# A change to a kernel

A Trainium2 kernel in raw Bass. Each change is traced through the code before it is run; then its result is given, and at the end why.

## The inputs

From the reference program:

~~~python
D_MODEL = 1024
BATCH = 1
SEQ = 256
DEPTH = 2
D_MIX = D_MODEL
GLA_HEADS = 4
GLA_DK = 64
GLA_DV = 128
GLA_QK = GLA_HEADS * GLA_DK
GLA_WIDTH = GLA_HEADS * GLA_DV
GLA_LOWRANK = 16
GLA_TAU = 16.0
GLA_CHUNK = 64
SSD_HEADS = 8
SSD_HEADDIM = 64
SSD_WIDTH = SSD_HEADS * SSD_HEADDIM
SSD_GROUPS = 2
SSD_STATE = 64
SSD_BC = SSD_GROUPS * SSD_STATE
SSD_CONV = 4
SSD_CONV_DIM = SSD_WIDTH + 2 * SSD_BC
SSD_CHUNK = 128
D_FF = 3584
N_EXPERTS = 8
TOP_K = 2
EPS = 1e-6
IN_SIZES = (GLA_QK, GLA_QK, GLA_WIDTH, GLA_WIDTH, GLA_LOWRANK,
            SSD_WIDTH, SSD_WIDTH, SSD_BC, SSD_BC, SSD_HEADS)
IN_SPLITS = [int(s) for s in np.cumsum(IN_SIZES)[:-1]]
D_IN_PROJ = int(sum(IN_SIZES))
DEPTH_2 = 1
GRID_W = 64
CTX_LEN = 256
N_MOD = 6
D_HY = 512
HY_ORDER = 2
HY_BANDS = 16
HY_EMB = 1 + 2 * HY_BANDS
HY_FFN = 64
HY_DECAY_TARGET = 1e-2
HY_FAST_PCT = 0.3
HY_SLOW_PCT = 1.5
NA_HEADS = 8
HEAD_DIM = 64
D_NA = NA_HEADS * HEAD_DIM
WIN_ROWS = 8
WIN_COLS = 16
ROPE_THETA = 10000.0
def setup_inputs(seed=0):
    out = dict(first_inputs(seed))
    for name, value in second_inputs(seed + 1).items():
        if name != "x":
            out[name + "_2"] = value
    return out
def setup_inputs(seed=0):
    import zlib
    import numpy as np
    out = dict(_drawn_inputs(seed))
    spreads = {}
    factors = {'gla_norm_w': 3.875,
     'conv_b': 3.036,
     'ssd_norm_w': 3.441,
     'norm1_g_2': 3.35,
     'b_in_2': 2.815,
     'hy_conv_b_2': 3.485,
     'hy_f1_b_2': 4.127,
     'hy_f2_b_2': 3.364,
     'hy_f3_b_2': 3.024,
     'hy_sin_freq_2': 6.095,
     'q_norm_g_2': 8.0,
     'k_norm_g_2': 22.097,
     'na_rpb_2': 64.0,
     'norm2_g_2': 8.0,
     'peer_u_2': 2.783}
    for name, (base, spread) in spreads.items():
        noise = np.random.default_rng([zlib.crc32(name.encode()), seed]).standard_normal(out[name].shape)
        drawn = base * np.exp(spread * noise) if base else spread * noise
        out[name] = jnp.asarray(drawn.astype(out[name].dtype))
    for name, factor in factors.items():
        out[name] = (out[name] * factor).astype(out[name].dtype)
    return out
~~~

## The kernel

This version passes the check below. Parts that the changes do not touch are left out, as marked.

~~~python
import math
from collections import deque
from contextlib import ExitStack
from itertools import chain
import numpy as np
import concourse.bass as bass
from concourse import mybir
ALU = mybir.AluOpType
ACT = mybir.ActivationFunctionType
AX = mybir.AxisListType
F32 = mybir.dt.float32
U32 = mybir.dt.uint32
# ... lines 13 to 15 left out
D = 1024
L = 256
EPS = 1e-6
SLOT = 4096
NSLOT = 5
ARENA = 22848
NHIGH = 6
BIG = -3.0e38
def layout(items):
    at, out = 0, {}
# ... lines 26 to 40 left out
HC, NHC = layout([("C", 512), ("S", 512), ("CI", 512), ("SI", 512), ("dec", 1024), ("ropeC", 256),
# ... lines 42 to 55 left out
        self.sems, self.at, self.counting = sems, {}, True
# ... lines 57 to 62 left out
    def mark(self, inst, name=None):
        inst.then_inc(self.sem, 1)
        self.n[self.name] += 1
        if name is not None:
            self.at[name] = self.now
        return inst
# ... lines 69 to 75 left out
        self.banks, self.emptied = banks, {}
        self.restart()
    def restart(self):
        self.n, self.held, self.bank, self.before = {}, {}, {}, {}
    def place(self, name, among=range(8)):
        n = self.n.get(among, 0)
        i, self.n[among] = among[n % len(among)], n + 1
        self.before[name], self.held[i], self.bank[name] = self.held.get(i), name, self.banks[i]
# ... lines 84 to 88 left out
        self.bufs, self.halves, self.sems = bufs, halves, sems
        self.emptied, self.loaded, self.buf, self.slot, self.half = {}, {}, {}, {}, {}
        self.restart()
    def restart(self):
        self.n, self.order, self.held, self.before = 0, list(range(len(self.bufs))), {}, {}
# ... lines 94 to 96 left out
        self.before[name] = list(dict.fromkeys(self.held[h] for h in halves if h in self.held))
# ... lines 98 to 115 left out
HALF = (4, 5, 6, 7)
# ... lines 117 to 131 left out
def program(nc, T):
    with ExitStack() as ctx:
        def sb(name, n, dt=F32):
            return ctx.enter_context(nc.sbuf_tensor(name, [128, n], dt))[:, :]
        def sem(name):
            return ctx.enter_context(nc.semaphore(name))
        P = Count({s: sem(f"pe_{s}") for s in STAGES})
        V = Count({s: sem(f"dve_{s}") for s in STAGES})
        A = Count({s: sem(f"act_{s}") for s in STAGES})
# ... lines 141 to 144 left out
        xT = sb("xT", 2048).rearrange("p (k t) -> p k t", k=8)
        mods = sb("mods", 4 * 48)
        small = sb("small", 32)
        accb = sb("accb", 1024)
        selb = sb("sel", 1024)
        with ExitStack() as stage:
            hflat = stage.enter_context(nc.sbuf_tensor("h", [128, 2048], F32))[:, :]
            slots = [stage.enter_context(nc.sbuf_tensor(f"ring{i}", [128, SLOT], F32))[:, :] for i in range(NSLOT)]
            arena = stage.enter_context(nc.sbuf_tensor("arena", [128, ARENA], F32))[:, :]
        hflat_r = sb("h_r", 2048, F32R)
        slots_r = [sb(f"ring_r{i}", SLOT, F32R) for i in range(NSLOT)]
        arena_r = sb("arena_r", ARENA, F32R)
        hT = hflat.rearrange("p (k t) -> p k t", k=8)
# ... lines 158 to 161 left out
        psum = ctx.enter_context(nc.psum_tensor("ps", [128, 4096], F32))[:, :]
        ps = Psum([psum[:, 512 * i:512 * i + 512] for i in range(8)])
        in_pv, in_x, in_cs, in_wide, in_sel, in_ms = [(sem(f"{n}_loaded"), 16) for n in
# ... lines 165 to 167 left out
        in_ctx, in_hc = (sem("ctx_loaded"), 16), (sem("hc_loaded"), 16)
        out_stored = (sem("out_stored"), 16)
        def pvc(name, i=0, n=1, rows=128):
            o = PV[name][0] + i
            return pv[0:rows, o:o + n]
# ... lines 173 to 180 left out
        def v4(x, k):
            return x.rearrange("p (k t) -> p k t", k=k)
        class Arena:
            def __init__(self, limit=ARENA):
                self.at, self.limit = 0, limit
            def __call__(self, n):
                a, self.at = self.at, self.at + n
                assert self.at <= self.limit, (self.at, self.limit)
                return arena[:, a:a + n]
        ident, ones, bones = cst("ident"), cst("ones"), cst("bones")
# ... lines 191 to 196 stand in the diff
                self.names = [self.name]
                self.bias, self.outs, self.waste = bias, outs, waste
# ... lines 199 to 244 left out
        def ffn_memory():
            buf, m = Arena(ARENA - 3336), Views()
            def both(n):
                o = buf.at
# ... lines 249 to 255 stand in the diff
            m.h = v4(buf(2048), 8)
            m.hh, m.hl = v4(hflat_r, 8), v4(arena_r[:, at:at + 2048], 8)
# ... lines 258 to 282 left out
        def second_memory():
# ... lines 284 to 304 left out
            m.filt, m.gate = filt, v4(filt, 16)
            m.kp = v4(zs[:, 4 * 258:4 * 258 + 2048], 8)
            m.kcp = v4(fb_, 8)
            m.yna, m.sq = v4(ctx_[:, 0:1024], 4), v4(ctx_[:, 1024:2048], 4)
            m.rr = v4(arena[:, ARENA - NHC:ARENA - NHC + 1024], 4)
            hct = arena[:, ARENA - NHC + 1024:ARENA - NHC + 2048]
            m.tmpb, m.st = hct[:, 0:256], hct[:, 256:264]
            kn_, kc_ = (x.rearrange("p k t -> p (k t)") for x in (m.kn, m.kc))
            m.sc = [kn_[:, 0:512], kn_[:, 512:1024]]
# ... lines 314 to 345 left out
        mx, fm, mo, se2, pr = mixer_memory(), ffn_memory(), moe_memory(), second_memory(), peer_memory()
# ... lines 347 to 372 left out
        def acc(m):
            return ps.banks[m // 2][:, 256 * (m % 2):256 * (m % 2) + 256]
        def half(b, j):
            return b[:, 256 * j:256 * j + 256]
        def sp(e):
            def load(name, src, rows=128):
                base, loaded = ring.place(name)
                for used in ring.free(name):
                    e.wait_ge(*used)
                e.dma_start(base[0:rows, 0:src.shape[1]], src).then_inc(loaded, 16)
# ... lines 383 to 389 left out
            e.dma_start(xT, T["xT"].rearrange("p (k t) -> p k t", k=8)).then_inc(in_x[0], 16)
# ... lines 391 to 426 left out
            e.wait_ge(*P["moe done"])
            e.wait_ge(*V["moe done"])
            e.wait_ge(*A["moe done"])
            n0 = list(ring.bytes)
            with e.If(e.value_load(mo.over, min_val=0, max_val=1)):
                experts(1)
# ... lines 433 to 445 stand in the diff
            load("bias", T["bias"])
            kept = ring.slot["bias"]
            ring.order, ring.n = [(kept + 1 + i) % NSLOT for i in range(NSLOT - 1)], 0
            hidden = list(behind["second"])
# ... lines 450 to 465 left out
            e.dma_start(T["out"].rearrange("(k p) t -> p k t", p=128), xT).then_inc(out_stored[0], 16)
            e.wait_ge(*out_stored)
        def pe(e):
            def bank(name, among=range(8)):
                b = ps.place(name, among)
                if ps.free(name):
                    e.wait_ge(*ps.free(name))
                return b
            def summed(out, pairs):
                for i, (a, b) in enumerate(pairs):
                    last = e.matmul(out, a, b, start=(i == 0), stop=(i == len(pairs) - 1))
                return last
# ... lines 478 to 484 left out
            def three(out, xs, ws, start, stop):
                e.matmul(out, xs[0], ws[0], start=start, stop=False, skip_group_check=True)
                e.matmul(out, xs[0], ws[1], start=False, stop=False, skip_group_check=True)
                return e.matmul(out, xs[1], ws[0], start=False, stop=stop, skip_group_check=True)
            def arrived(name):
                e.wait_ge(*ring.loaded[name])
            def done(name):
                ring.emptied[name] = P.now
            def proj(tile, c0, nch, rhs, name, among=range(8)):
                for m0 in range(0, nch, 2):
                    b = bank((*name, m0 // 2), among)
                    for j in range(2):
# ... lines 497 to 506 stand in the diff
            P.stage("ada")
            e.wait_ge(*in_cs)
            norm(("norm1", 0))
            def mixer(l):
                m = mx
                P.stage(f"mix{l}")
# ... lines 513 to 520 stand in the diff
                done(("w_in", l, "rest"))
                b = bank(("la", l))
                e.wait_ge(*in_wide)
                e.wait_ge(*V["alr", l])
# ... lines 525 to 637 left out
                for n in range(2):
                    arrived(("w_out", l, n))
                    tile = cols_of(("w_out", l, n))
                    for mm in range(4 * n, 4 * n + 4):
                        c = 128 * (mm - 4 * n)
# ... lines 643 to 651 stand in the diff
                    for mm in range(4 * n, 4 * n + 4):
                        c = 128 * (mm - 4 * n)
                        for k in range(4, 8):
# ... lines 655 to 661 stand in the diff
                    bank(("ff", i), (i,))
                def split(*unit):
                    e.wait_ge(*V["low", unit])
                    return fm.high[dense_at[unit] % NHIGH], ring_low[ring.half[unit]]
                def down(f):
                    e.wait_ge(*V["ff low", f, 3])
                    for h in range(2):
                        high, low = (v4(p, 2) for p in split("down", f, h))
                        for j in range(2):
                            acts = fm.acth[f % 2][:, 2 * h + j, :], fm.actl[f % 2][:, 2 * h + j, :]
# ... lines 672 to 679 stand in the diff
                    high, low = (v4(p, 8) for p in split(w, f, j // 2))
                    c = slice(128 * (j % 2), 128 * (j % 2) + 128)
                    for k in range(8):
                        if f == 0 and j == 0 and w == "gate":
                            e.wait_ge(*V["h low", k])
# ... lines 685 to 687 left out
                for f in range(7):
                    for j in range(4):
# ... lines 690 to 692 left out
                        if j % 2:
                            done(("gate", f, j // 2))
# ... lines 695 to 709 stand in the diff
                        b = bank(("htm", t, q))
                        P.mark(turned(b, [hT[:, 4 * q + k, 128 * t:128 * t + 128] for k in range(4)]),
# ... lines 712 to 717 left out
            def experts(turn):
# ... lines 719 to 731 left out
                def split(unit):
                    e.wait_ge(*V["low", unit])
                    return m.high[unit_at[unit] % NHIGH], ring_low[ring.half[unit]]
# ... lines 735 to 744 left out
                def down(i):
                    x, f = divmod(i, 7)
                    if f == 0:
                        for n in range(2):
                            bank(("my", turn, x, n), (3 + n,))
                    e.wait_ge(*V["act low", turn, i])
                    for h in range(2):
                        high, low = (v4(p, 2) for p in split(("md", turn, i, h)))
                        for j in range(2):
                            acts = m.ath[:, 2 * h + j, :], m.atl[:, 2 * h + j, :]
                            for n in range(2):
                                c = slice(512 * n, 512 * n + 512)
                                last = three(ps.banks[3 + n], acts, (high[:, j, c], low[:, j, c]),
                                             f == 0 and h == 0 and j == 0, f == 6 and h == 1 and j == 1)
                        P.mark(last, ("md", turn, i, h))
                        done(("md", turn, i, h))
# ... lines 761 to 770 left out
                for i in range(56):
                    x, f = divmod(i, 7)
                    if f == 0:
                        e.wait_ge(*V["xg low", turn, x])
# ... lines 775 to 787 left out
                down(55)
# ... lines 789 to 798 stand in the diff
            experts(0)
            P.at["moe done"] = P.now
            e.wait_ge(*V["moe done"])
            e.wait_ge(*A["moe done"])
# ... lines 803 to 815 left out
            def piece(c0, i, n, rhs, ready):
                def f():
                    if i == 0:
# ... lines 819 to 828 stand in the diff
                return f
            def piece_tm(i, rhs, ready):
                def f():
                    if i == 0:
# ... lines 833 to 839 stand in the diff
                    if i == 3:
# ... lines 841 to 848 left out
            for i, (wname, rows) in enumerate((("f1w", 33), ("f2w", 64), ("f3w", 64))):
# ... lines 850 to 852 left out
                src = hcc("feats", rows=33) if i == 0 else m.ha[0:64, :]
# ... lines 854 to 930 left out
            for i, (h, t) in enumerate(its):
                b = bank(("turn", i))
                e.wait_ge(*V["scaled", i])
# ... lines 934 to 964 left out
            def query(h, quarters=range(4)):
                tile = cols_of(("w_pq", h // 2))
# ... lines 967 to 976 stand in the diff
# ... lines 977 to 1001 left out
            for t in range(2):
                for q in range(2):
                    bank(("peer", t, q), (2 * t + q,))
                for n in range(32):
# ... lines 1006 to 1012 left out
                    for j in range(4):
                        rows = row_buffer(4 * g + j)[0]
                        for c in range(8):
                            last = e.matmul(ps.banks[2 * t + c // 4][:, 128 * (c % 4):128 * (c % 4) + 128],
                                            rows[:, 1024 + 128 * c:1152 + 128 * c], m.diag[g % 2][:, j, :],
                                            start=(n == 0 and j == 0 and c % 4 == 0), stop=(n == 31 and j == 3),
                                            skip_group_check=True)
# ... lines 1020 to 1022 left out
        def dve(e):
            def v(inst, name=None):
                V.mark(inst, name)
                e.wait_ge(*V.now)
            def emptied(name):
                ps.emptied[name] = V.now
# ... lines 1029 to 1051 stand in the diff
                    if name == ("norm2", 0) and k:
                        h_low(k - 1)
                if name == ("norm2", 0):
                    h_low(7)
            def h_low(k):
                e.wait_ge(*A["h high", k])
                v(e.scalar_tensor_tensor(fm.hl[:, k, :], fm.h[:, k, :], mod[0][:, 24 + k:25 + k],
                                         fm.hh[:, k, :].bitcast(F32), ALU.add, ALU.subtract), ("h low", k))
            def dense_low(*unit):
# ... lines 1061 to 1068 stand in the diff
                    tile = v4(ring.buf[name], n)
                    e.wait_ge(*ring.loaded[name])
                    e.wait_ge(*A[t.ready])
# ... lines 1072 to 1078 left out
            def some(pieces, n):
# ... lines 1080 to 1088 stand in the diff
                m = mx
                V.stage(f"mix{l}")
                hidden = chain.from_iterable(ada(t) for t in behind[f"mix{l}"])
                b = taken(("alr", l))
                v(e.tensor_copy(m.alr[0:16, :], b[0:16, 0:256]), ("alr", l))
# ... lines 1094 to 1194 left out
                for n in range(3):
# ... lines 1196 to 1198 left out
                    for h in range(4):
                        r = slice(64 * (h % 2), 64 * (h % 2) + 64)
                        at = 256 * (h // 2) + 128 * (h % 2)
                        src = b[r, at:at + 128]
# ... lines 1203 to 1219 left out
                for g in range(2):
                    r = slice(64 * g, 64 * g + 64)
# ... lines 1222 to 1232 stand in the diff
                for c in range(4):
                    b = taken(("y", l, c))
                    v(e.scalar_tensor_tensor(m.yT[:, c, :], m.xc[:, c, :], pvc(f"d_skip{l}", c), b[:, 0:256],
# ... lines 1236 to 1258 stand in the diff
                        dense_low("down", f - 1, 1)
                    if f > 1:
                        e.wait_ge(*P["down", f - 2])
                    for j in range(4):
# ... lines 1263 to 1267 left out
                        e.wait_ge(*A["ff high", f, j])
                        v(e.tensor_tensor(fm.actl[f % 2][:, j, :], fm.sil[:, j, :],
                                          fm.acth[f % 2][:, j, :].bitcast(F32), ALU.subtract), ("ff low", f, j))
                        if j % 2 and f < 6:
                            dense_low("gate", f + 1, j // 2)
                            dense_low("up", f + 1, j // 2)
# ... lines 1274 to 1285 stand in the diff
                v(e.tensor_copy(m.lg, taken("router")[:, 0:16]))
# ... lines 1287 to 1462 left out
                      ("conv in", 1) if o == 0 else "hyena done")
# ... lines 1464 to 1472 stand in the diff
                for p in range(2):
                    b = taken(("rope", x, p))
                    two, r2 = xx[:, 2 * p:2 * p + 2, :], m.rr[:, 2 * p:2 * p + 2, :]
                    v(e.tensor_tensor(r2, v4(b, 2), rope[1], ALU.mult))
                    emptied(("rope", x, p))
                    v(e.tensor_tensor(two, two, rope[0], ALU.mult))
                    v(e.tensor_tensor(two, two, r2, ALU.add))
            e.wait_ge(*G["kp zero"])
            for h in range(8):
                r = slice(64 * (h % 2), 64 * (h % 2) + 64)
                v(e.tensor_copy(m.kp[r, h, :], m.kn[r, h // 2, :]), "kp")
# ... lines 1484 to 1497 left out
            def scaled(i):
# ... lines 1499 to 1501 left out
                v(e.tensor_scalar(p_, p_, m.st[:, c3 + 2:c3 + 3], None, ALU.mult), ("scaled", i))
            e.wait_ge(*ring.loaded["bias"])
# ... lines 1504 to 1506 left out
            hidden = chain.from_iterable(ada(t) for t in behind["second"])
# ... lines 1508 to 1525 left out
            for n in range(2):
# ... lines 1527 to 1535 stand in the diff
            def top16(vals, out_v, out_i):
# ... lines 1537 to 1608 left out
        def act(e):
            def a(out, src, func, name=None, **kw):
                A.mark(e.activation(out, src, func, **kw), name)
                e.wait_ge(*A.now)
            def emptied(name):
                ps.emptied[name] = A.now
# ... lines 1615 to 1636 stand in the diff
                if n >= NHIGH:
                    e.wait_ge(*ring.emptied[dense[n - NHIGH]])
                a(fm.high[n % NHIGH], ring.buf[unit], ACT.Copy, ("high", unit))
# ... lines 1640 to 1642 left out
            A.stage("ada")
# ... lines 1644 to 1649 stand in the diff
                e.wait_ge(*V["dt", l])
# ... lines 1651 to 1695 left out
                for p in range(2):
# ... lines 1697 to 1712 stand in the diff
                        dense_high("down", f - 1, 1)
                    if f > 1:
                        e.wait_ge(*P["down", f - 2])
                    for j in range(4):
                        b = taken(("gu", f, j))
                        if f:
                            e.wait_ge(*V["ff low", f - 1, j])
# ... lines 1720 to 1725 left out
                    if f == 0:
                        e.wait_ge(*in_c2)
                        for cond in (cond1, cond2):
# ... lines 1729 to 1734 stand in the diff
                e.wait_ge(*in_c2_again)
# ... lines 1736 to 1743 left out
            def experts(turn):
# ... lines 1745 to 1751 left out
                def high(w, i, h):
# ... lines 1753 to 1755 left out
                    if n >= NHIGH:
                        e.wait_ge(*P[units[n - NHIGH]])
# ... lines 1758 to 1763 left out
                def down(x):
                    e.wait_ge(*P["md", turn, 7 * x + 6, 1])
                    if x:
                        e.wait_ge(*P["mout", turn, x - 1, 3])
                    for n in range(2):
                        a(m.ysb[:, 512 * n:512 * n + 512], ps.bank["my", turn, x, n], ACT.Copy, ("ysb", turn, x))
                        emptied(("my", turn, x, n))
# ... lines 1771 to 1795 left out
                high("md", 55, 0)
# ... lines 1797 to 1814 stand in the diff
            experts(0)
            A.at["moe done"] = A.now
            e.wait_ge(*P["moe done"])
            e.wait_ge(*V["moe done"])
            A.stage("moe2")
            with e.If(e.value_load(mo.over, min_val=0, max_val=1)):
                experts(1)
# ... lines 1822 to 1833 stand in the diff
            def biased(c0, i, dst, col):
# ... lines 1835 to 1847 left out
            pieces += [biased(1536, i, m.qn, 12) for i in range(2)]
# ... lines 1849 to 1856 stand in the diff
                fill()
# ... lines 1858 to 1870 left out
            pieces = [biased(3072 + 512 * n, i, m.gate[:, 4 * n:4 * n + 4, :], 24 + 4 * n)
                      for n in range(4) for i in range(2)]
# ... lines 1873 to 1879 stand in the diff
            for h in range(8):
# ... lines 1881 to 1907 left out
# ... lines 1908 to 1917 stand in the diff
# ... lines 1918 to 1924 left out
            def exp_gates(t, h):
                gate = m.gate[t][:, 16 * h:16 * h + 16]
# ... lines 1927 to 1951 left out
        def pool(e):
            def g(inst, name=None):
                G.mark(inst, name)
                e.wait_ge(*G.now)
# ... lines 1956 to 1962 stand in the diff
# ... lines 1963 to 1965 left out
            e.wait_ge(*V["first done"])
# ... lines 1967 to 1984 left out
        for engine in (sp, pe, dve, act, pool):
# ... lines 1986 to 2087 left out
    r, qc, i, kc = np.arange(4), np.arange(64), np.arange(4), np.arange(64)
    dr = (i[None, :] - r[:, None] + 7)[:, None, :, None]
    dcx = (np.clip(kc[None, :] - qc[:, None], -15, 15) + 15)[None, :, None, :]
    bias = x["na_rpb_2"][0][:, dr, dcx].reshape(8, 2, 128, 256).transpose(2, 1, 0, 3).reshape(128, 4096)
# ... lines 2092 to 2117 left out
        for name, at in (("qk", 0), ("v", 512), ("g", 1024), ("z", 1552), ("xs", 2064)):
# ... lines 2119 to 2121 left out
    ins, T = {}, {}
# ... lines 2123 to 2125 left out
        T[name] = nc.dram_tensor(f"in_{name}", a.shape, mybir.dt.from_np(a.dtype), kind="ExternalInput").ap()
# ... lines 2127 to 2130 left out
~~~

## The check

Each version is built for the chip and then run in the instruction-level simulator with its race detector on. The run must end, and the outputs must be finite and agree with the reference within bounds. A version can fail by a data race, a semaphore race, a deadlock, NaN or inf, wrong values, a read of memory that it has not written, or a refusal by the build. The simulator fills memory that was never written with NaN and refuses most reads of bytes that still belong to an earlier tile. The race detector takes semaphore waits and drains, with what follows from them, as order. Queue order serves between TensorE's matmuls and transposes, except in the row-tile case below; on another engine it does not order a compute instruction's write after an earlier compute instruction's read, whatever the distance. It also counts as data races, when nothing orders them, two engines on one PSUM bank and 32-partition quadrant, reads included; two matmuls from different row tiles of one tiling mode into one bank and quadrant; and two Pool instructions in which different Q7 cores both read or both write the same 16 partitions, the cores being counted from each operand's start partition. A wait on an engine's compute instruction covers its earlier compute instructions. Most reads of SBUF or PSUM bytes last written under another tensor's name are refused, padding included.

## Change 1, to the kernel above

~~~diff
--- before.py
+++ after.py
@@ -191,6 +191,7 @@
         m2 = mods[:, 96:192].rearrange("p (c m) -> p c m", c=2)
         mod = [mods[:, 0:48], mods[:, 48:96], m2[:, 0, :], m2[:, 1, :]]
         scr_end = arena[:, ARENA - 3336:ARENA - 1024]
+        eps, spare = small[:, 26:27], small[:, 27:28]
         class Ada:
             def __init__(self, name, w, n, s, ready, bias, outs, waste):
                 self.name, self.w, self.n, self.s, self.ready = (name, n), w[n], n, s, ready
@@ -249,7 +250,7 @@
                 buf(2 * n)
                 return arena_r[:, o:o + n], arena_r[:, o + n:o + 2 * n]
             buf(NHIGH * 2048)
-            m.high = [arena_r[:, 2048 * i:2048 * i + 2048] for i in range(NHIGH)]
+            m.high = [arena_r[:, 2048 * i:2048 * i + 2048] for i in (2, 3, 4, 5, 0, 1)]
             acts = [both(1024) for _ in range(2)]
             m.acth, m.actl = ([v4(x[i], 4) for x in acts] for i in range(2))
             at = buf.at
@@ -433,13 +434,13 @@
             with e.Else():
                 for s, (at, to) in enumerate(zip(n0, ring.bytes)):
                     e.sem_inc(ring.sems[s], to - at)
+            for n in range(2):
+                load(("w_in2", 512 * n), T["w_in2"][n])
             e.wait_ge(*P["norm done"])
             e.wait_ge(*V["first done"])
             e.wait_ge(*A["norm done"])
             e.dma_start(hc, T["hc"]).then_inc(in_hc[0], 16)
             e.dma_start(se2.ctxT, T["ctxT"].rearrange("(k p) t -> p k t", p=128)).then_inc(in_ctx[0], 16)
-            for n in range(2):
-                load(("w_in2", 512 * n), T["w_in2"][n])
             load("f4", T["f4w"], 64)
             for n in range(2, 8):
                 load(("w_in2", 512 * n), T["w_in2"][n])
@@ -497,10 +498,23 @@
                         c = c0 + 128 * (m0 + j)
                         last = summed(half(b, j), [(tile[:, k, c:c + 128], rhs[:, k, :]) for k in range(8)])
                     P.mark(last, (*name, m0 // 2))
-            def norm(name, n=8):
-                b = bank(name)
-                e.wait_ge(*A[name, "squares"])
-                P.mark(summed(b[:, 0:256], [(ones, sq_of[name][:, k, :]) for k in range(n)]), name)
+            def norm_sum(name, p, among=HALF):
+                if p == 0:
+                    bank(name, among)
+                e.wait_ge(*A[name, "squares", p])
+                for k in (2 * p, 2 * p + 1):
+                    last = e.matmul(ps.bank[name][:, 0:256], ones, sq_of[name][:, k, :], start=(k == 0),
+                                    stop=(k == 7), skip_group_check=True)
+                if p == 3:
+                    P.mark(last, name)
+            def norm(name):
+                for p in range(4):
+                    norm_sum(name, p, range(8))
+            def summed_as(out, pairs, name):
+                for i, (a, b) in enumerate(pairs):
+                    e.wait_ge(*A[name, i])
+                    last = e.matmul(out, a, b, start=(i == 0), stop=(i == len(pairs) - 1))
+                return last
             sq_of = {n: v4(s[:, 0:2048], 8) for n, s in (
                 (("norm1", 0), scr_end), (("norm1", 1), scr_end), (("norm2", 0), scr_end), (("norm2", 1), scr_end),
                 ("final", scr_end), ("norm_x", se2.scr), ("norm_ctx", se2.scr), ("norm_peer", pr.scr))}
@@ -513,8 +527,8 @@
                 arrived(("w_in", l, "rest"))
                 tile = cols_of(("w_in", l, "rest"), 280)
                 b = bank(("alr", l))
-                e.wait_ge(*A["hT", "norm1", l])
-                P.mark(summed(b[0:16, 0:256], [(tile[:, k, 264:280], hT[:, k, :]) for k in range(8)]), ("alr", l))
+                P.mark(summed_as(b[0:16, 0:256], [(tile[:, k, 264:280], hT[:, k, :]) for k in range(8)],
+                                 ("hT", "norm1", l)), ("alr", l))
                 b = bank(("dt", l))
                 P.mark(summed(b[0:8, 0:256], [(tile[:, k, 256:264], hT[:, k, :]) for k in range(8)]), ("dt", l))
                 proj(tile, 0, 2, hT, ("bc", l))
@@ -643,9 +657,10 @@
                         for k in range(4):
                             e.matmul(acc(mm), tile[:, k, c:c + 128], m.merged[:, k, :],
                                      start=(k == 0 and mm % 2 == 0), stop=False, skip_group_check=True)
-                b = bank(("ynorm", l), HALF)
-                e.wait_ge(*A["ysq", l])
-                P.mark(summed(b[:, 0:256], [(ones, m.ysq[:, k, :]) for k in range(4)]), ("ynorm", l))
+                    if n == 0:
+                        b = bank(("ynorm", l), HALF)
+                        e.wait_ge(*A["ysq", l])
+                        P.mark(summed(b[:, 0:256], [(ones, m.ysq[:, k, :]) for k in range(4)]), ("ynorm", l))
                 e.wait_ge(*V["merged", l])
                 for n in range(2):
                     tile = cols_of(("w_out", l, n))
@@ -655,7 +670,10 @@
                             last = e.matmul(acc(mm), tile[:, k, c:c + 128], m.merged[:, k, :], start=False,
                                             stop=(k == 7), skip_group_check=True)
                         P.mark(last, ("mix", l, mm))
+                        if mm % 2 and mm > 1:
+                            norm_sum(("norm2", l), mm // 2 - 1)
                     done(("w_out", l, n))
+                norm_sum(("norm2", l), 3)
             def dense_ffn():
                 P.stage("ffn0")
                 for i in range(4):
@@ -672,8 +690,7 @@
                             for m in range(8):
                                 c = slice(128 * m, 128 * m + 128)
                                 last = three(acc(m), (high[:, j, c], low[:, j, c]), acts,
-                                             f == 0 and h == 0 and j == 0 and m % 2 == 0,
-                                             f == 6 and h == 1 and j == 1)
+                                             f == 0 and h == 0 and j == 0 and m % 2 == 0, False)
                         P.mark(last, ("down", f))
                         done(("down", f, h))
                 def first(w, f, j, out):
@@ -695,15 +712,27 @@
                             done(("up", f, j // 2))
                     if f:
                         down(f - 1)
-                down(6)
+                e.wait_ge(*V["ff low", 6, 3])
+                halves = [[v4(p, 2) for p in split("down", 6, h)] for h in range(2)]
+                for m in range(8):
+                    c = slice(128 * m, 128 * m + 128)
+                    for j in range(4):
+                        high, low = (x[:, j % 2, c] for x in halves[j // 2])
+                        last = three(acc(m), (high, low), (fm.acth[0][:, j, :], fm.actl[0][:, j, :]), False, j == 3)
+                    P.mark(last, ("ff", m))
+                    if m % 2 and m > 1:
+                        norm_sum(("norm1", 1), m // 2 - 1)
+                for h in range(2):
+                    done(("down", 6, h))
+                norm_sum(("norm1", 1), 3)
             def route():
                 m = mo
                 P.stage("moe")
                 b = bank("router")
-                e.wait_ge(*A["hT", "norm2", 1])
                 for t in range(2):
-                    last = summed(b[:, 8 * t:8 * t + 8],
-                                  [(hT[:, k, 128 * t:128 * t + 128], m.rw[:, k, :]) for k in range(8)])
+                    last = summed_as(b[:, 8 * t:8 * t + 8],
+                                     [(hT[:, k, 128 * t:128 * t + 128], m.rw[:, k, :]) for k in range(8)],
+                                     ("hT", "norm2", 1))
                 P.mark(last, "router")
                 for t in range(2):
                     for q in range(2):
@@ -789,10 +818,7 @@
                 combine(7, (0, 1, 2, 3))
             for l in range(2):
                 P.stage(f"norm{l}")
-                if l:
-                    norm(("norm1", l))
                 mixer(l)
-                norm(("norm2", l))
                 if l == 0:
                     dense_ffn()
             route()
@@ -819,10 +845,9 @@
                         arrived(("w_in2", c0))
                     tile = cols_of(("w_in2", c0))
                     b = bank(("p2", c0, i))
-                    e.wait_ge(*A[ready])
                     for j in range(2):
                         c = 128 * (2 * (i % 2) + j)
-                        last = summed(half(b, j), [(tile[:, k, c:c + 128], rhs[:, k, :]) for k in range(8)])
+                        last = summed_as(half(b, j), [(tile[:, k, c:c + 128], rhs[:, k, :]) for k in range(8)], ready)
                     P.mark(last, ("p2", c0, i))
                     if i == n - 1:
                         done(("w_in2", c0))
@@ -833,7 +858,7 @@
                         arrived(("w_in2", 2560))
                     tile = cols_of(("w_in2", 2560))
                     b = bank(("p2", 2560, i))
-                    e.wait_ge(*A[ready])
+                    e.wait_ge(*A[ready, 7])
                     t = i % 2
                     P.mark(summed(b, [(rhs[:, k, 128 * t:128 * t + 128], tile[:, k, :]) for k in range(8)]
                                     + [(ones[0:1, :], pvc("bv", 0, 512, rows=1))]), ("p2", 2560, i))
@@ -967,10 +992,11 @@
                 for i in quarters:
                     if i == 0:
                         arrived(("w_pq", h // 2))
-                        e.wait_ge(*A["hT peer"])
                         bank(("pq", h), ASIDE)
                     c, out = 256 * (h % 2) + 128 * (i // 2), half(ps.bank["pq", h], i // 2)
                     for k in range(4 * (i % 2), 4 * (i % 2) + 4):
+                        if h == 0:
+                            e.wait_ge(*A["hT peer", k])
                         last = e.matmul(out, tile[:, k, c:c + 128], hT[:, k, :], start=(k == 0), stop=(k == 7))
                 if i == 3:
                     P.mark(last, ("pq", h))
@@ -1029,23 +1055,17 @@
             def taken(name):
                 e.wait_ge(*P[name])
                 return ps.bank[name]
-            def rstd(name, src, scale, out):
-                v(e.tensor_scalar(out, src, scale, EPS, ALU.mult, ALU.add))
-                emptied(name)
+            def rstd(name, out):
+                e.wait_ge(*A["root", name])
                 v(e.reciprocal(out, out), ("rstd", name))
             def norm(name, src, g, sc, dst, scratch, first=False):
                 r, gs = scratch[:, 2048:2304], scratch[:, 2304:2312]
-                if name == ("norm2", 0):
-                    dense_low("gate", 0, 0)
-                if not first:
-                    rstd(name, taken(name)[:, 0:256], 1.0 / D, r)
-                if name == ("norm2", 0):
-                    dense_low("up", 0, 0)
-                e.wait_ge(*A["root", name])
                 if sc is None:
                     v(e.tensor_copy(gs, g))
                 else:
                     v(e.scalar_tensor_tensor(gs, sc, 1.0, g, ALU.add, ALU.mult))
+                if not first:
+                    rstd(name, r)
                 for k in range(8):
                     v(e.scalar_tensor_tensor(dst[:, k, :], src[:, k, :], gs[:, k:k + 1], r, ALU.mult, ALU.mult),
                       ("scaled", name, k))
@@ -1061,8 +1081,8 @@
                 e.wait_ge(*A["high", unit])
                 v(e.tensor_tensor(ring_low[ring.half[unit]], ring.buf[unit],
                                   fm.high[dense_at[unit] % NHIGH].bitcast(F32), ALU.subtract), ("low", unit))
-            def residual(src, gate, m):
-                v(e.scalar_tensor_tensor(xT[:, m, :], src, gate[:, m:m + 1], xT[:, m, :], ALU.mult, ALU.add))
+            def residual(src, gate, m, name=None):
+                v(e.scalar_tensor_tensor(xT[:, m, :], src, gate[:, m:m + 1], xT[:, m, :], ALU.mult, ALU.add), name)
             def ada(t):
                 n = 4 // len(t.names)
                 for h, name in enumerate(t.names):
@@ -1080,9 +1100,10 @@
                 for _ in range(n):
                     next(pieces, None)
             V.stage("ada")
+            v(e.memset(eps, EPS), "eps")
             e.wait_ge(*in_pv)
             some(ada(ada0[0]), 4)
-            rstd(("norm1", 0), taken(("norm1", 0))[:, 0:256], 1.0 / D, scr_end[:, 2048:2304])
+            rstd(("norm1", 0), scr_end[:, 2048:2304])
             for t in ada0[1:4]:
                 some(ada(t), 4)
             def mixer(l):
@@ -1222,11 +1243,9 @@
                     v(e.tensor_copy(m.s1[r, 4 * g:4 * g + 4, :],
                                     b[r, 256 * g:256 * g + 256].rearrange("p (h q) -> p h q", h=4)), ("s1", l))
                 emptied(("s1", l))
-                some(hidden, 2)
+                some(hidden, 6)
                 for p in range(2):
-                    b = taken(("onorm", l, p))
-                    rstd(("onorm", l, p), v4(b, 2), 1.0 / 128, m.orr[:, 2 * p:2 * p + 2, :])
-                e.wait_ge(*A["root", ("onorm", l, 1)])
+                    rstd(("onorm", l, p), m.orr[:, 2 * p:2 * p + 2, :])
                 v(e.scalar_tensor_tensor(m.oT, m.oT, pvc(f"gla_norm_w{l}"), m.orr, ALU.mult, ALU.mult))
                 e.wait_ge(*A["g", l])
                 v(e.tensor_tensor(m.merged[:, 0:4, :], m.oT, m.gT, ALU.mult), ("merged o", l))
@@ -1236,23 +1255,24 @@
                                              ALU.mult, ALU.add))
                     emptied(("y", l, c))
                     v(e.tensor_tensor(m.yT[:, c, :], m.yT[:, c, :], m.zT[:, c, :], ALU.mult), ("y", l))
-                rstd(("ynorm", l), taken(("ynorm", l))[:, 0:256], 1.0 / 512, m.rr1)
-                e.wait_ge(*A["root", ("ynorm", l)])
+                some(hidden, 99)
+                rstd(("ynorm", l), m.rr1)
                 for c in range(4):
                     v(e.scalar_tensor_tensor(m.merged[:, 4 + c, :], m.yT[:, c, :], pvc(f"ssd_norm_w{l}", c), m.rr1,
                                              ALU.mult, ALU.mult), ("merged", l))
-                some(hidden, 24)
+                if l == 0:
+                    dense_low("gate", 0, 0)
+                    dense_low("up", 0, 0)
                 for i in range(4):
                     e.wait_ge(*P["mix", l, 2 * i + 1])
                     for mm in (2 * i, 2 * i + 1):
-                        residual(acc(mm), mod[l][:, 16:24], mm)
+                        residual(acc(mm), mod[l][:, 16:24], mm, ("x", "mix", l, i))
                     emptied(("mix", l, i))
-                V.at["x", "mix", l] = V.now
+                    if l == 0 and i < 2:
+                        dense_low(("gate", "up")[i], 0, 1)
             def dense_ffn():
                 V.stage("ffn0")
                 hidden = chain.from_iterable(ada(t) for t in behind["ffn0"])
-                dense_low("gate", 0, 1)
-                dense_low("up", 0, 1)
                 for f in range(7):
                     if f:
                         dense_low("down", f - 1, 0)
@@ -1274,12 +1294,10 @@
                 some(hidden, 99)
                 dense_low("down", 6, 0)
                 dense_low("down", 6, 1)
-                e.wait_ge(*P["down", 6])
                 for m in range(8):
-                    residual(acc(m), mod[0][:, 40:48], m)
-                for i in range(4):
-                    emptied(("ff", i))
-                V.at["x", "ffn"] = V.now
+                    e.wait_ge(*P["ff", m])
+                    residual(acc(m), mod[0][:, 40:48], m, ("x", "ffn", m // 2))
+                    emptied(("ff", m // 2))
             def route():
                 m = mo
                 V.stage("moe")
@@ -1464,9 +1482,7 @@
             rope = [hcc(n).unsqueeze(1).to_broadcast([128, 2, 256]) for n in ("ropeC", "ropeS")]
             for x, xx, g in (("q", m.qn, "qg"), ("k", m.kn, "kg"), ("kc", m.kc, "kg")):
                 for p in range(2):
-                    b = taken(("qknorm", x, p))
-                    rstd(("qknorm", x, p), v4(b, 2), 1.0 / 64, m.rr[:, 2 * p:2 * p + 2, :])
-                e.wait_ge(*A["root", ("qknorm", x, 1)])
+                    rstd(("qknorm", x, p), m.rr[:, 2 * p:2 * p + 2, :])
                 v(e.scalar_tensor_tensor(xx, xx, pvc(g), m.rr, ALU.mult, ALU.mult), ("normed", x))
                 if x == "kc":
                     continue
@@ -1527,9 +1543,8 @@
                 for p in range(2):
                     b = taken(("mix2", n, p))
                     for j in range(2):
-                        residual(half(b, j), mod[2][:, 16:24], 4 * n + 2 * p + j)
+                        residual(half(b, j), mod[2][:, 16:24], 4 * n + 2 * p + j, ("x", "second", 2 * n + p))
                     emptied(("mix2", n, p))
-            V.at["x", "second"] = V.now
             m = pr
             V.stage("peer")
             norm("norm_peer", xT, pvc("norm2_g", 0, 8), mod[2][:, 32:40], hT, m.scr)
@@ -1615,22 +1630,25 @@
             def taken(name):
                 e.wait_ge(*P[name])
                 return ps.bank[name]
-            def root(name, out):
-                e.wait_ge(*V["rstd", name])
-                a(out, out, ACT.Sqrt, ("root", name))
-            def norm(name, src, sh, dst, scratch, done):
-                a(v4(scratch[:, 0:2048], 8), src, ACT.Square, (name, "squares"))
-                if name == ("norm2", 0):
-                    dense_high("gate", 0, 0)
-                    dense_high("up", 0, 0)
-                root(name, scratch[:, 2048:2304])
+            def root(name, src, n, out):
+                e.wait_ge(*P[name])
+                a(out, src, ACT.Sqrt, ("root", name), scale=1.0 / n, bias=eps)
+                emptied(name)
+            def table(func):
+                a(spare, eps, func)
+            def norm(name, src, ready, sh, dst, scratch, done):
+                squares = v4(scratch[:, 0:2048], 8)
+                for p in range(4):
+                    e.wait_ge(*ready(p))
+                    a(squares[:, 2 * p:2 * p + 2, :], src[:, 2 * p:2 * p + 2, :], ACT.Square, (name, "squares", p))
+                root(name, ps.bank[name][:, 0:256], D, scratch[:, 2048:2304])
                 if sh is not None:
                     for k in range(8):
                         e.wait_ge(*V["scaled", name, k])
                         if name == ("norm2", 0):
                             a(fm.hh[:, k, :], dst[:, k, :], ACT.Identity, ("h high", k), bias=sh[:, k:k + 1])
                         else:
-                            a(dst[:, k, :], dst[:, k, :], ACT.Identity, done, bias=sh[:, k:k + 1])
+                            a(dst[:, k, :], dst[:, k, :], ACT.Identity, (done, k), bias=sh[:, k:k + 1])
             def dense_high(*unit):
                 n = dense_at[unit]
                 e.wait_ge(*ring.loaded[unit])
@@ -1644,6 +1662,7 @@
             e.wait_ge(*in_pv)
             e.wait_ge(*in_c)
             a(cond0, cond0, ACT.Silu, "silu c")
+            e.wait_ge(*V["eps"])
             def mixer(l):
                 m = mx
                 A.stage(f"mix{l}")
@@ -1697,16 +1716,19 @@
                     a(m.gT[:, 2 * p:2 * p + 2, :], v4(taken(("g", l, p)), 2), ACT.Silu, ("g", l))
                     emptied(("g", l, p))
                 for p in range(2):
-                    root(("onorm", l, p), m.orr[:, 2 * p:2 * p + 2, :])
+                    root(("onorm", l, p), v4(ps.bank["onorm", l, p], 2), 128, m.orr[:, 2 * p:2 * p + 2, :])
                 e.wait_ge(*V["y", l])
                 a(m.ysq, m.yT, ACT.Square, ("ysq", l))
-                root(("ynorm", l), m.rr1)
+                root(("ynorm", l), ps.bank["ynorm", l][:, 0:256], 512, m.rr1)
+                if l == 0:
+                    for h in range(2):
+                        dense_high("gate", 0, h)
+                        dense_high("up", 0, h)
             def dense_ffn():
                 A.stage("ffn0")
                 for cond, src in ((cond1, T["cond"][1]), (cond2, T["cond"][2])):
                     e.dma_start(cond, src).then_inc(in_c2[0], 16)
-                dense_high("gate", 0, 1)
-                dense_high("up", 0, 1)
+                table(ACT.Silu)
                 for f in range(7):
                     if f:
                         dense_high("down", f - 1, 0)
@@ -1729,6 +1751,7 @@
                             a(cond, cond, ACT.Silu, "silu c2")
                 dense_high("down", 6, 0)
                 dense_high("down", 6, 1)
+                table(ACT.Sqrt)
             def route():
                 m = mo
                 A.stage("moe")
@@ -1797,18 +1820,18 @@
                 high("md", 55, 1)
                 act_high(55)
                 down(7)
+                table(ACT.Sqrt)
             for l in range(2):
                 A.stage(f"norm{l}")
-                if l == 0:
-                    e.wait_ge(*in_x)
-                else:
-                    e.wait_ge(*V["x", "ffn"])
-                norm(("norm1", l), xT, mod[l][:, 0:8], hT, scr_end, ("hT", "norm1", l))
+                norm(("norm1", l), xT, lambda p: V["x", "ffn", p] if l else in_x, mod[l][:, 0:8], hT, scr_end,
+                     ("hT", "norm1", l))
+                table(ACT.Exp)
                 mixer(l)
-                e.wait_ge(*V["x", "mix", l])
                 if l:
+                    e.wait_ge(*V["x", "mix", l, 3])
                     e.dma_start(accb, T["cond"][1]).then_inc(in_c2_again[0], 16)
-                norm(("norm2", l), xT, mod[l][:, 24:32], hT if l else fm.h, scr_end, ("hT", "norm2", l))
+                norm(("norm2", l), xT, lambda p: V["x", "mix", l, p], mod[l][:, 24:32], hT if l else fm.h, scr_end,
+                     ("hT", "norm2", l))
                 if l == 0:
                     dense_ffn()
             route()
@@ -1822,12 +1845,10 @@
             with e.Else():
                 e.sem_inc(A.sem, A.n["moe2"])
             A.stage("second")
-            e.wait_ge(*V["x", "moe"])
-            norm("final", xT, None, xT, scr_end, None)
+            norm("final", xT, lambda p: V["x", "moe"], None, xT, scr_end, None)
             A.at["norm done"] = A.now
             m = se2
-            e.wait_ge(*V["first done"])
-            norm("norm_x", xT, mod[2][:, 0:8], hT, m.scr, "hT x")
+            norm("norm_x", xT, lambda p: V["scaled", "final", 2 * p + 1], mod[2][:, 0:8], hT, m.scr, "hT x")
             def fill():
                 if pieces:
                     pieces.pop(0)()
@@ -1849,8 +1870,7 @@
             pieces += [biased(2048, i, m.kn if i < 2 else m.kc, 16) for i in range(4)]
             pieces += [values(i, m.v_tm if i < 2 else m.vc_tm) for i in range(4)]
             fill()
-            e.wait_ge(*in_ctx)
-            norm("norm_ctx", m.ctxT, mod[3][:, 0:8], m.ctxT, m.scr, "hT ctx")
+            norm("norm_ctx", m.ctxT, lambda p: in_ctx, mod[3][:, 0:8], m.ctxT, m.scr, "hT ctx")
             for i in range(3):
                 e.wait_ge(*V["phase", i])
                 a(m.ha[0:64, :], m.ha[0:64, :], ACT.Sin, ("sin", i))
@@ -1873,7 +1893,7 @@
             for x, xx in (("q", m.qn), ("k", m.kn), ("kc", m.kc)):
                 a(m.sq, xx, ACT.Square, ("qksq", x))
                 for p in range(2):
-                    root(("qknorm", x, p), m.rr[:, 2 * p:2 * p + 2, :])
+                    root(("qknorm", x, p), v4(ps.bank["qknorm", x, p], 2), 64, m.rr[:, 2 * p:2 * p + 2, :])
                 fill()
             e.wait_ge(*G["kcp zero"])
             e.wait_ge(*V["normed", "kc"])
@@ -1908,10 +1928,10 @@
             while pieces:
                 fill()
             a(m.filt, m.filt, ACT.Sigmoid, "sigmoid")
+            table(ACT.Sqrt)
             m = pr
             A.stage("peer")
-            e.wait_ge(*V["x", "second"])
-            norm("norm_peer", xT, mod[2][:, 24:32], hT, m.scr, "hT peer")
+            norm("norm_peer", xT, lambda p: V["x", "second", p], mod[2][:, 24:32], hT, m.scr, "hT peer")
             def query(h):
                 b = taken(("pq", h))
                 if h > 1:
@@ -1956,7 +1976,7 @@
             m = mx
             for l in range(2):
                 G.stage(f"mix{l}")
-                e.wait_ge(*A["hT", "norm1", l])
+                e.wait_ge(*A[("hT", "norm1", l), 7])
                 for z in (m.xbc[:, :, 0:3], m.kep, m.bpad, m.gm, m.ktp, m.attm, m.spad):
                     g(e.memset(z, 0.0), ("zero", l))
                 e.wait_ge(*V["ktp", l])
~~~

### Trace

1. The diff, hunk by hunk.
- Names: `eps` and `spare` take `small` columns 26 and 27.
- `m.high` order becomes 2, 3, 4, 5, 0, 1, so dense units 0..3 use arena 4096..12288.
- sp: two `w_in2` loads move ahead of the waits on `P["norm done"]`, `V["first done"]` and `A["norm done"]`.
- pe: `norm_sum` works by pairs with a `HALF` bank, and `summed_as` waits per k. `ynorm`, the norm2 sums and the norm1 sums sit inside the mix and down-6 loops. Router, `p2` and `pq` get new names.
- dve: `rstd` becomes a wait on `A["root", name]` plus a reciprocal. `gs` is written earlier, the `dense_low` calls move, residuals get names, hidden work moves ahead of `ynorm`, and the onorm and qknorm loops change.
- act: `root` becomes Sqrt(src/n + eps) straight from PSUM. The wait on `V["rstd", name]` goes. `table` is added, squares go by pairs, `dense_high` moves into the mixer, and `V["first done"]` is dropped before norm_x.
- pool: the wait is renamed to k = 7.

2. `eps` and `spare`. DVE writes `eps` at `V["eps"]`, and ACT waits for that before its first norm. Each `table` call writes `spare` and reads `eps`, and `a` waits for `A.now` after every activation. Whether columns 26 and 27 of `small` serve anything else stands in lines left out. An SBUF [128,1] bias and a PSUM source are legal for ScalarE, and the output is fp32.

3. Key names. ACT marks `(name, "squares", p)` and PE waits for `A[name, "squares", p]`, the same tuple. ACT marks `(done, k)` with done = ("hT","norm1",l). `summed_as` waits for `A[name, i]`, i = 0..7, and pool waits for `A[("hT","norm1",l), 7]`. They agree.

4. Norm2 pairs: does PE wait for something that waits for PE? PE marks mix 0..3, then `norm_sum(.., 0)` waits for squares 0. ACT needs `V["x","mix",l,0]`, for which DVE needs `P["mix",l,1]`, already issued. After mix 5 comes p = 1, after mix 7 p = 2, and then p = 3, which needs only mix 7. The matmul order closes. Bank: one of 4..7, with acc in 0..3, so start at k = 0 clears no partial sum of the mix.

5. For l = 0, ACT runs four `dense_high` before squares 0, and each waits for its ring load. If each unit takes one slot of 4096, four units plus two `w_out` tiles are six slots against five. The fourth then needs `w_out 0` emptied. `done(("w_out", l, 0))` records `P.now`, which is mix 3, because `norm_sum` marks only at p = 3. Mix 3 is issued before the wait for squares 0, so under that count there is no cycle. The load order with the ada tiles is left out.

6. Those `dense_high` writes reach arena 4096..12288 while DVE still reads `yT` and `rr1` and PE reads `merged`. Mixer addresses are left out, so this remains undecided.

7. Down 6. Each m is accumulated with start False. Stop falls at j = 3. `P["ff", m]` frees DVE for m, and `V["x","ffn",m//2]` frees ACT for the pair. For m = 3 the chain needs ff 0 and 1, already issued. The norm1 squares go to `scr_end`, above the FFN limit of ARENA - 3336, so they miss the FFN buffers.

8. Early `w_in2` loads. Both go through `ring.free` after the If/Else, and sp has already waited for the three "moe done" marks. Slot reuse is covered by those waits.

9. Final and norm_x. Squares p wait for `V["scaled","final",2p+1]`, so `xT` chunks 2p and 2p+1 are already rescaled. The ACT writes to `se2.scr` begin before DVE ends `final`. DVE then still reads only `scr_end` and `xT`. The hc DMA fills the arena's end once "norm done" and "first done" have passed, beside norm_x. The exact place of `se2.scr` is left out.

10. The removed wait `e.wait_ge(*V["rstd", name])`, where `out` is reused: qknorm. `m.rr` is one buffer for q, k and kc. ACT now runs, per x: `a(m.sq, xx, ACT.Square, ...)`, then for p = 0, 1 `root(("qknorm", x, p), ..., m.rr[:, 2 * p:2 * p + 2, :])`, then `fill()`. Inside `root` the only wait is `P[name]`.
DVE for x = "q": reciprocal on rr[0:2] and rr[2:4], then the multiply marked `("normed","q")`. Then for rope p = 0, 1: `v(e.tensor_tensor(r2, v4(b, 2), rope[1], ALU.mult))`, `emptied(("rope", x, p))`, `two *= rope[0]`, `two += r2`, with `r2 = m.rr[:, 2*p:2*p+2, :]`.

11. What can order ACT's `root(("qknorm","k",1))`, which writes rr[2:4], after DVE's read of rr[2:4] in the last q add? In the old code DVE itself overwrote rr for k, and ACT touched it only after `V["rstd", ...]`, so the order came with DVE. Now a route must pass through a mark at or after that add. The add is an unnamed `v(...)`. `emptied(("rope","q",1))` records a value two instructions earlier, right after the r2 multiply, so a PE wait for that bank does not reach the add. DVE's next mark is the reciprocal in `rstd(("qknorm","k",0))`. The printed ACT code no longer waits for that name, and its old waiter is the removed line. The next after it is the reciprocal for k, p = 1, which itself follows `A["root", ("qknorm","k",1)]` and so cannot precede that write.

12. Could unseen PE lines close this? PE's `qknorm k` matmuls need `A["qksq","k"]` and a free bank. PE rope q can wait for `V["normed","q"]`, which lies before r2 is even written. No named DVE mark exists between the add and the k reciprocals, so only a wait on `("rstd", ("qknorm","k",0))` could serve, and nothing printed makes one. `fill()` waits on a PE `p2` mark and adds no such mark. The same pattern repeats with the k rope against `root` for kc. If PE issues all qknorm sums before rope, even the multiply that reads rr as q's rstd is exposed.

13. Onorm and ynorm use `m.orr` and `m.rr1` once per layer, and between layers many waits intervene. The norm `r` at `scr_end[2048:2304]` is rewritten only after ACT has seen `("scaled", name, 7)`. These do not share the fault.

14. Weighing: the undecided points include mixer addresses, `small` columns, ring order and the place of `se2.scr`. The `m.rr` reuse is an unordered ScalarE write against a VectorE read on printed lines, and a detector that goes by waits should report it on every schedule. It would come in the second stage unless an unseen overlap of the mixer fires earlier, which would be a data race too. The forecast is a data race.

Verdict before the run: it fails with a data race (chance of passing: 6 in 100).

### Result

The version failed with a data race.

~~~text
PsumBankConflict: PSUM bank conflict (core 0): DVE READ(ps) and the earlier PE WRITE(ps) both use PSUM bank 0, partitions 0-31, and nothing orders them: the earlier instruction is PE instruction #2296 and engine DVE is only synchronized with PE instructions through #2284.
Prior Instruction I-4198 :  PE Matmult out=[dt.float32@ps_set+256:[[4096, 128], [1, 256]]] in=[dt.float32r@arena_r_set+13056:[[22848, 128], [1, 256]], dt.float32r@ring_r0_set+3200:[[4096, 128], [1, 128]]] start_tensor_calc=False stop_tensor_calc=True tile_size=(128, 128) tile_position=(0, 0)  update:S[pe_ffn0]++1
Current Instruction I-19884 : DVE TensorScalarPtr wait:S[pe_ffn0]>=41 out=[dt.float32@xT_set:[[2048, 128], [1, 256]]] in=[dt.float32@ps_set:[[4096, 128], [1, 256]], dt.float32@mods_set+40:[[192, 128], [1, 1]], dt.float32@xT_set:[[2048, 128], [1, 256]]] op0=AluOpType.mult reverse0=False op1=AluOpType.add reverse1=False apply_transpose=False is_tensor_scalar_addr=False is_scalar_tensor_tensor=True is_tensor_tensor_scan=False negate_second_output=False  update:S[dve_ffn0]++1
~~~

## Trying a fix

The write is `acc(1)`: PSUM offset 256, bank 0, the last matmul of m = 1. The read is the first residual, `xT` offset 0 with gate column 40, from `acc(0)` in the same bank. Four j times three matmuls make twelve per m, which is the gap from #2284 to #2296. The added `e.wait_ge(*P["ff", m])` releases DVE after m = 0, while PE fills the other half of bank 0. Step 7 missed that two m share a bank. The repair must wait for the odd m of the pair, as the mix loop does; the pairwise norm sums stay. The fault of steps 10 to 12 is separate: `root` overwrites `m.rr` without waiting for the last rope add. A mark at the top of each DVE turn, awaited before the roots, supplies that order.

~~~diff
--- before.py
+++ after.py
@@ -1296,5 +1296,5 @@
                 dense_low("down", 6, 1)
                 for m in range(8):
-                    e.wait_ge(*P["ff", m])
+                    e.wait_ge(*P["ff", m | 1])
                     residual(acc(m), mod[0][:, 40:48], m, ("x", "ffn", m // 2))
                     emptied(("ff", m // 2))
@@ -1482,4 +1482,5 @@
             rope = [hcc(n).unsqueeze(1).to_broadcast([128, 2, 256]) for n in ("ropeC", "ropeS")]
             for x, xx, g in (("q", m.qn, "qg"), ("k", m.kn, "kg"), ("kc", m.kc, "kg")):
+                V.at["rr free", x] = V.now
                 for p in range(2):
                     rstd(("qknorm", x, p), m.rr[:, 2 * p:2 * p + 2, :])
@@ -1893,4 +1894,5 @@
             for x, xx in (("q", m.qn), ("k", m.kn), ("kc", m.kc)):
                 a(m.sq, xx, ACT.Square, ("qksq", x))
+                e.wait_ge(*V["rr free", x])
                 for p in range(2):
                     root(("qknorm", x, p), v4(ps.bank["qknorm", x, p], 2), 64, m.rr[:, 2 * p:2 * p + 2, :])
~~~

Both halves of a bank are complete before DVE reads either, and PE reaches the odd m before its wait for the pair's squares, so no cycle arises. The `m.rr` wait asks for less than the removed wait on `V["rstd", name]` at the same place, so it should add no deadlock. The second stage has not been shown clean: `pr.scr` is now written while the last output sums may run, and `se2.scr` starts early. Those addresses are left out, so a further overlap is possible. Chance of passing: 66 in 100.

The patched version deadlocked.

~~~text
DeadlockException: Deadlock detected!
simulate(): machine quiescent with 44 timeline(s) still parked — deadlock:
  core 0 I-20301: parked on SemWait { wait: SyncWait { sync_type: semaphore, id: 105, ant_name: Some("pe_mix1"), wait_mode: sem_ge_imm, wait_value: Some(47), wait_reg: None }, receive_overhead_ns: 7 }
  core 0 I-20303: parked on DeviceAcquire { device: Engine { engine: DVE, component: WAIT_STAGE }, role: OTHER, parts: DeviceParts { mask: 65535, mode: 0 } }
  core 0 I-20305: parked on DeviceAcquire { device: Engine { engine: DVE, component: WAIT_STAGE }, role: OTHER, parts: DeviceParts { mask: 65535, mode: 0 } }
  core 0 I-269: parked on SemWait { wait: SyncWait { sync_type: semaphore, id: 105, ant_name: Some("pe_mix1"), wait_mode: sem_ge_imm, wait_value: Some(49), wait_reg: None }, receive_overhead_ns: 0 }
[cut]
~~~

### A second try, on top of the first

The PSUM fault of the first try is gone; a deadlock that it hid now shows. The message, cut after four entries, has DVE waiting for `pe_mix1` 47 and another wait for 49. Those counts fit mix 5 and mix 7, likely the residual of pair 2 and sp's wait for the slot of `w_out` 1. After mix 3, PE enters `norm_sum(("norm2", l), 0)` and waits for squares 0. For l = 1, ACT first executes the change's `e.wait_ge(*V["x", "mix", l, 3])`, ahead of the `accb` DMA. That residual needs mix 7, which PE issues only after squares 0 and 1. Step 4 overlooked this wait; layer 0 has none. The repair keeps the wait and DMA together but places them after `norm`, whose pairwise waits let PE finish first.

~~~diff
--- before.py
+++ after.py
@@ -1829,9 +1829,9 @@
                 table(ACT.Exp)
                 mixer(l)
+                norm(("norm2", l), xT, lambda p: V["x", "mix", l, p], mod[l][:, 24:32], hT if l else fm.h, scr_end,
+                     ("hT", "norm2", l))
                 if l:
                     e.wait_ge(*V["x", "mix", l, 3])
                     e.dma_start(accb, T["cond"][1]).then_inc(in_c2_again[0], 16)
-                norm(("norm2", l), xT, lambda p: V["x", "mix", l, p], mod[l][:, 24:32], hT if l else fm.h, scr_end,
-                     ("hT", "norm2", l))
                 if l == 0:
                     dense_ffn()
~~~

ACT now squares pair 0 once residual 0 is done, so PE passes to mix 5 and mix 7 and the cycle is open. The DMA still follows every residual and precedes the printed ACT wait on `in_c2_again`. A left-out waiter between would be the new risk. The experts and the second stage remain unproven: early `w_in2` loads, `se2.scr` and `pr.scr` rest on addresses and orders left out, and any of them may hold another fault. Chance of passing: 66 in 100.

The patched version passed the check.

The pass confirms the bank wait and the moved `accb` wait as cures; the patched version was not run on a chip. The `m.rr` hunk was never tested alone, so the race it guards against is unproven. It orders ScalarE's k and kc roots after the whole of the previous rope, and the `accb` DMA now starts after `norm`. The pairwise sums remain. In the second try, tying 49 to sp and the slot of `w_out` 1 is an inference over left-out lines.

## Why change 1 failed

Disjoint columns do not help. The rule, given by the check and by the Trainium skill's page on PSUM, goes by bank and 32-partition quadrant. Before the change `e.wait_ge(*P["down", 6])` covered all eight outputs.

The second fault has its own rule: once a producer waits in the middle of its loop for a consumer, that consumer must not first wait for the loop's end. Before the change `norm(("norm2", l))` followed the whole mixer on PE, so ACT could wait for every residual ahead of the `accb` DMA without closing a cycle.

On a chip the fault would show if the accesses overlapped in time. That page says the hardware does not arbitrate: it raises `PSUM_COLLISION`, status 1004, and colliding reads mostly return wrong data.

The trace in hindsight. The forecast was right, but by a wrong cause: steps 10 to 12 and 14 rest it on `m.rr`, not on the FFN bank.

Step 7 is false where it says "`P["ff", m]` frees DVE for m". For even m the bank is still being written by m + 1, until ff m + 1. Step 14 is false in "It would come in the second stage": the message names `pe_ffn0` and `dve_ffn0`.

Step 4 is false for l = 1 in "The matmul order closes". There ACT first waits for `V["x", "mix", l, 3]`, which needs mix 7, and the first patched version deadlocked in `pe_mix1`.

The `m.rr` race was not shown by any run: the failing version and the first patched version both stopped before the second stage, and the patched version has the added wait. It is likely real, though step 12 rests on unseen PE lines.

Steps 2, 5, 6 and 9 left doubts on omitted lines. The pass shows no fault from them, but not the addresses or the load order. Step 13's "many waits intervene" is a guess.

To carry over. When a wait on a whole matmul group is split into one wait per output, map each output to its PSUM bank and 32-partition quadrants, and check that every matmul into them is ordered before the read or after it, not only those into the columns that are read. Then follow the consumer in every layer, and look for an older wait on the whole group that stands before the new partial ones.
